# A change to a kernel

A Trainium2 kernel in raw Bass. Each change is traced through the code before it is run; then its result is given, and at the end why.

## The inputs

From the reference program:

~~~python
D_MODEL = 2048
BATCH = 1
SEQ = 256
DEPTH = 1
N_MEM = 256
NORM_EPS = 1e-6
SSD_WIDTH = D_MODEL // 2
SSD_HEAD_DIM = 64
SSD_HEADS = SSD_WIDTH // SSD_HEAD_DIM
SSD_GROUPS = 2
SSD_HEADS_PER_GROUP = SSD_HEADS // SSD_GROUPS
SSD_STATE = 128
SSD_CONV = 4
SSD_CHUNK = 128
SSD_CONV_DIM = SSD_WIDTH + 2 * SSD_GROUPS * SSD_STATE
SSD_IN = SSD_WIDTH + SSD_CONV_DIM + SSD_HEADS
RWKV_WIDTH = D_MODEL - SSD_WIDTH
RWKV_HEAD_DIM = 64
RWKV_HEADS = RWKV_WIDTH // RWKV_HEAD_DIM
RWKV_DECAY_RANK = 96
RWKV_AAA_RANK = 96
RWKV_GATE_RANK = 256
RWKV_IN = 3 * RWKV_WIDTH + RWKV_DECAY_RANK + RWKV_AAA_RANK + RWKV_GATE_RANK
RWKV_LN_EPS = 64e-5
MIX_WIDTH = SSD_WIDTH + RWKV_WIDTH
D_IN = SSD_IN + RWKV_IN
XATTN_HEADS = 4
XATTN_HEAD_DIM = D_MODEL // XATTN_HEADS
D_FF = 4 * D_MODEL
GRID_W = 64
CTX_LEN = 256
D_MIX = D_MODEL
HEAD_DIM = 128
NA_WIDTH = D_MIX // 2
NA_HEADS = NA_WIDTH // HEAD_DIM
NA_KH = 8
NA_KW = 16
FN_WIDTH = D_MIX // 4
FN_GROUPS = 4
HY_ORDER = 2
HY_BANDS = 16
def setup_inputs(seed=0):
    out = dict(first_inputs(seed))
    for name, value in second_inputs(seed + 1).items():
        if name != "x":
            out[name + "_2"] = value
    return out
def setup_inputs(seed=0):
    import zlib
    import numpy as np
    out = dict(_drawn_inputs(seed))
    spreads = {}
    factors = {'norm_mix_g': 2.709,
     'ssd_conv_b': 6.753,
     'ssd_norm_g': 4.999,
     'rwkv_w2': 7.308,
     'rwkv_a0': 4.184,
     'rwkv_k_k': 4.581,
     'rwkv_k_a': 3.123,
     'rwkv_ln_w': 8.0,
     'rwkv_ln_b': 8.0,
     'norm_x_g': 8.0,
     'norm_mem_g': 8.0,
     'norm_ffn_g': 3.398,
     'final_norm_g': 2.852,
     'norm1_g_2': 8.0,
     'norm2_g_2': 21.844,
     'na_rpb_2': 64.0,
     'hy_conv_b_2': 40.078,
     'hy_b1_2': 7.274,
     'hy_b2_2': 8.0,
     'hy_freq_2': 8.0,
     'hy_bias_2': 8.0,
     'mix_norm_g_2': 35.392,
     'ffn_conv_b_2': 24.304,
     'final_norm_g_2': 20.679}
    for name, (base, spread) in spreads.items():
        noise = np.random.default_rng([zlib.crc32(name.encode()), seed]).standard_normal(out[name].shape)
        drawn = base * np.exp(spread * noise) if base else spread * noise
        out[name] = jnp.asarray(drawn.astype(out[name].dtype))
    for name, factor in factors.items():
        out[name] = (out[name] * factor).astype(out[name].dtype)
    return out
~~~

## The kernel

This version passes the check below. Parts that the changes do not touch are left out, as marked.

~~~python
from contextlib import ExitStack
from itertools import accumulate, islice
import concourse.bass as bass
from concourse import mybir
F32 = mybir.dt.float32
F32R = mybir.dt.float32r
ACT = mybir.ActivationFunctionType
ALU = mybir.AluOpType
AX_X = mybir.AxisListType.X
ADD, SUB, MUL, MAX, MIN = ALU.add, ALU.subtract, ALU.mult, ALU.max, ALU.min
P = 128
T = 256
# ... lines 13 to 29 left out
COLS = [("norm_mix_g", 16), ("conv_w", 48), ("conv_b", 12), ("ssd_g", 8), ("ssd_d", 8), ("dt_bias", 1),
# ... lines 31 to 34 left out
        ("hy_b2", 1), ("hy_freq", 1), ("one", 1), ("eps6", 1), ("eps64", 1), ("zero", 1)]
MATS = ["ident", "ones", "bones"]
MATS1 = ["cm", "l1", "t1", "t2", "t4", "t8", "t16", "t32", "strict", "incl"]
def offsets(items):
    out, at = {}, 0
# ... lines 40 to 43 left out
class Count:
    def __init__(self, sem, by):
        self.sem, self.by, self.n, self.points, self.total = sem, by, 0, {}, 0
    def up(self, *points):
        self.n += self.by
        for point in points:
            self.points[point] = self.n
        return self.sem, self.by
    def at(self, *point):
        return self.sem, self.points.get(point[0] if len(point) == 1 else point, self.by)
    def now(self):
        return self.sem, self.n
    def end(self):
        return self.sem, max(self.total, self.by)
# ... lines 58 to 118 left out
def weave(main, extra, per, times=1):
# ... lines 120 to 135 left out
def build(nc, A_, out):
    top = ExitStack()
    with top:
# ... lines 139 to 144 left out
        def scope(side="left"):
# ... lines 146 to 148 left out
        PSUM = top.enter_context(nc.psum_tensor("psum", [P, 8, 512], F32))
# ... lines 150 to 156 left out
        MT = new("mats", [P, len(MATS) * P])
# ... lines 158 to 161 left out
        ident, ones, bones = (MT[:, i * P:(i + 1) * P] for i in range(3))
# ... lines 163 to 194 left out
        rk, new = scope("right")
# ... lines 196 to 218 left out
        LD, CC, IC, KK, RT = (new(n, [P, 4, T]) for n in ("rld", "rc", "ric", "rkk", "rrt"))
        BT, KT, VT, AT = (new(n, [P, 2, 512]) for n in ("rbt", "rkt", "rvt", "rat"))
        LA, MB, MK, XI = (new(n, [P, 2, 512]) for n in ("rla", "rmb", "rmk", "rxt"))
# ... lines 222 to 228 left out
        SQR, RN, KM = (t[:, :, :].rearrange("p a n -> p (a n)").rearrange("p (j t) -> p j t", t=T) for t in (LA, MB, MK))
        B2, K2R = SQR, KM
        G2 = CC[:, :, :].rearrange("p a t -> p (a t)").rearrange("p (k n) -> p k n", k=2)
        M1C = M1[:, 0:len(MATS1) * P].rearrange("p (i t) -> p i t", t=P)
        mask = {n: M1C[:, i, 0:64] for i, n in enumerate(["eye"] + MATS1[1:])}
# ... lines 234 to 236 left out
        xt, new = scope("right")
        XT = new("xt", [P, 16, T])
        r0, new = scope("right")
# ... lines 240 to 254 left out
        r1, new = scope("right")
# ... lines 256 to 302 left out
        GP = new("gp", [P, 4, T + 2])
# ... lines 304 to 308 left out
        def col(name, j=0, rows=P):
            return PK[0:rows, off[name] + j:off[name] + j + 1]
# ... lines 311 to 316 left out
        fn, spt, ssd, mem, rw, mx = (Stage(count, n) for n in ("fnorm", "spec", "ssd", "mem", "rwkv", "mix"))
        res, xat, ctx, ff1, sn = (Stage(count, n) for n in ("res", "xattn", "ctx", "ffn1", "norm2"))
        inn, nat, hyn, fou, mgd, ff2 = (Stage(count, n) for n in ("inner", "na", "hyena", "fourier", "merged", "ffn2"))
# ... lines 320 to 323 left out
        d_xt, d_kx, d_cx, d_ms, d_df, d_fc, d_sp, d_out = (landing(n) for n in ("xt", "kx", "cx", "ms", "df", "fc", "sp", "out"))
# ... lines 325 to 330 left out
        def plan(name, w, k0, kt, spans, by, together=1):
            PL[name] = []
            for group in [spans[:together]] + [[span] for span in spans[together:]]:
                ck = min(CS // group[0][1], 4)
                ids = [[] for _ in group]
                for (c0, n), mine in zip(group, ids):
                    PL[name].append((len(blocks_made), c0, n, mine))
                    blocks_made.append(by)
                for k in range(0, kt, ck):
                    m = min(ck, kt - k)
                    for (c0, n), mine in zip(group, ids):
# ... lines 342 to 370 left out
        made(plan("xo", "xattn_wo", 0, 16, cols(0, 2048, 256), "v", 2))
# ... lines 372 to 394 left out
        def landed(e, i):
            e.wait_ge(w_in[i % NR].sem, 16 * (i // NR + 1))
# ... lines 397 to 481 left out
        def gemm_wide_p(e, blocks, X, need, carry=None, each_k=False):
            for i, bi, ci, g, n, k0, m, ids in in_order(blocks):
# ... lines 484 to 491 left out
                for j, kk in [(j, kk) for kk in range(m) for j in range(nt)] if singly else [(j, kk) for j in range(nt) for kk in range(m)]:
# ... lines 493 to 496 left out
                    e.matmul(both_of(g, j), w_hi[:, kk, s:s + 128], X[:, k, :], start=k == 0, stop=False, skip_group_check=True)
                    x = e.matmul(first_of(g, j), w_lo[:, kk, s:s + 128], X[:, k, 0:T], start=False, stop=last, skip_group_check=True)
# ... lines 499 to 559 left out
        def ada_first_v(e):
            e.wait_ge(*d_mt.at("all"))
            e.reduce_max(CB[:, :], ident.rearrange("p (c r) -> p r c", r=32)[:, 0:2, :], AX_X).then_inc(*ada.v.up("comb"))
# ... lines 563 to 660 left out
        def norm_a(e, s, src, tmp, rs, n_eps, H, gain=None, shift=None, need=None):
            if need:
                need(e)
            e.activation(tmp[:, 0:4, :], src[:, 0:4, :], ACT.Square).then_inc(*s.a.up(("sq", 0)))
            yield
            for g in range(1, 4):
                if g > 1:
                    e.wait_ge(*s.g.at("sum", g - 1))
                e.activation(tmp[:, 4:8, :], src[:, 4 * g:4 * g + 4, :], ACT.Square).then_inc(*s.a.up(("sq", g)))
# ... lines 670 to 724 left out
        def norm_v(e, s, src, tmp, rs, H, L, gain, shift, free=None, gains=None):
# ... lines 726 to 737 left out
            yield from normed_v(e, s, src, tmp, rs, H, L, gain, shift)
        def normed_v(e, s, src, tmp, rs, H, L, gain, shift):
# ... lines 740 to 743 left out
            for g in range(4):
# ... lines 745 to 747 left out
                if shift:
                    x = e.tensor_tensor(t, src[:, 4 * g:4 * g + 4, :], bc(rs, 1, [P, 4, T]), MUL)
                else:
                    for j in range(4):
                        x = e.scalar_tensor_tensor(t[:, j, :], src[:, 4 * g + j, :], gain(4 * g + j), rs, MUL, MUL)
# ... lines 753 to 760 left out
        def sums_a(e, s, src, tmp, rs, rc=None, weight=None):
            e.activation(tmp[:, 0:4, :], src[:, 0:4, :], ACT.Square).then_inc(*s.a.up(("sq", 0)))
            yield weight
            for g in range(1, 4):
                if g > 1:
                    e.wait_ge(*s.g.at("sum", g - 1))
                e.activation(tmp[:, 4:8, :], src[:, 4 * g:4 * g + 4, :], ACT.Square).then_inc(*s.a.up(("sq", g)))
# ... lines 768 to 871 left out
        def spectrum_v(e):
            d = [HD[:, i, :] for i in range(3)]
            yield
            for layer, bias in enumerate(("hy_b1", "hy_b2")):
                e.wait_ge(*spt.p.at("layer", layer))
                e.tensor_scalar(d[0], PSUM[0:64, 6 + layer, 0:T], col(bias, rows=64), col("hy_freq", rows=64), ADD,
# ... lines 878 to 887 left out
                e.tensor_scalar(d[0], d[0], 3.1415925, -3.1415925, MIN, MAX).then_inc(*spt.v.up(("turned", layer)))
# ... lines 889 to 902 left out
        def spectrum_a(e):
            d = [HD[:, i, :] for i in range(3)]
            yield
            for layer in range(2):
                e.wait_ge(*spt.v.at("turned", layer))
# ... lines 908 to 943 left out
        def ssd_v(e):
# ... lines 945 to 956 left out
            e.tensor_scalar(d[0], d[0], col("dt_bias", rows=16), None, ADD).then_inc(*ssd.v.up())
# ... lines 958 to 977 left out
            for c in range(2):
                e.wait_ge(*ssd.p.at("xt", c))
# ... lines 980 to 985 left out
            for c in range(2):
# ... lines 987 to 992 left out
                for b in range(4, 8):
                    h4 = slice(4 * b - 16, 4 * b - 12)
# ... lines 995 to 1039 left out
        def ssd_a(e):
# ... lines 1041 to 1045 left out
            e.activation(d[2][:, 0:1], col("a_log", rows=16), ACT.Exp)
# ... lines 1047 to 1050 left out
            e.activation(d[1], d[1], ACT.Ln, bias=col("one", rows=16)).then_inc(*ssd.a.up("ln"))
# ... lines 1052 to 1058 left out
            for c in range(2):
# ... lines 1060 to 1063 left out
                for b in range(4, 8):
                    h4 = slice(4 * b - 16, 4 * b - 12)
# ... lines 1066 to 1091 left out
        def ssd_p(e):
# ... lines 1093 to 1099 left out
            for c in range(2):
                e.transpose(PSUM[:, 4, 32 * c:32 * c + 16], d[0][:, 128 * c:128 * c + 128], ident[0:16, 0:16])
                x = e.transpose(PSUM[:, 4, 32 * c + 16:32 * c + 32], CSR[:, 128 * c:128 * c + 128], ident[0:16, 0:16])
            x.then_inc(*ssd.p.up("dtt"))
            e.wait_ge(*ssd.a.at("xs", 3))
            for c in range(2):
                for g in range(2):
                    sl = slice(3 + 128 * c, 131 + 128 * c)
# ... lines 1108 to 1110 left out
            for g in range(2):
                x = e.transpose(PSUM[:, 6, g * 128:g * 128 + 128], XB[:, 8 + g, 3:131], ident)
# ... lines 1113 to 1115 left out
            for c in range(2):
# ... lines 1117 to 1120 left out
                for j in range(8):
                    x = e.transpose(PSUM[:, 4 + 2 * c + j // 4, (j % 4) * 128:(j % 4) * 128 + 128],
                                    XB[:, j, 3 + 128 * c:131 + 128 * c], ident)
                x.then_inc(*ssd.p.up(("xt", c)))
# ... lines 1125 to 1161 left out
            for b in range(4, 8):
                for j in (2 * b - 8, 2 * b - 7):
                    for c in range(2):
                        x = e.transpose(PSUM[:, b, (j % 2) * T + 128 * c:(j % 2) * T + 128 * c + 128],
                                        YK[:, c, 128 * j:128 * j + 128], ident)
                x.then_inc(*ssd.p.up(("yt", b)))
            yield
            for g in range(2):
                yield
                e.wait_ge(*ssd.a.at("zsq", g))
                for i in range(4):
                    x = e.matmul(PSUM[:, 4 + g, 0:T], ones, ZZ[:, 4 * g + i, :], start=i == 0, stop=i == 3)
                x.then_inc(*ssd.p.up(("ss", g)))
                yield
        def row(j):
            return (j + 2) % 28
        def UU(a, b):
            return RK[:, row(a):row(a) + b - a, 1:T + 1]
        def U(j):
            return RK[:, row(j), 1:T + 1]
        def two(b):
            return PSUM[:, b:b + 2, :].rearrange("p b (j t) -> p (b j) t", t=T)
        def flat(t):
            return t.rearrange("p a t -> p (a t)")
        LEVELS = (2, 4, 8, 16, 32)
        def m8(n):
            return bc(mask[n], 1, [P, 8, 64])
        def m24(n):
            return bc(bc(mask[n], 1, [P, 4, 64]), 1, [P, 2, 4, 64])
        def by8(t):
            return t.rearrange("p (h t) -> p h t", t=64)
        def by24(t):
# ... lines 1194 to 1199 stand in the diff
                self.key, self.b0, self.b1 = (hf, tq), 4 + 2 * tq, 5 + 2 * tq
                self.LT, self.LV = flat(KK[:, :, :])[:, c], flat(IC[:, :, :])[:, c]
                self.X = flat(RK[:, row(8 + 4 * hf):row(8 + 4 * hf) + 4, :])[:, c]
                self.Z, self.ML, self.XT = X4[:, tq, :], X4[:, 2 + tq, :], XI[:, tq, :]
                self.LA, self.MB, self.MK = LA[:, tq, :], MB[:, tq, :], MK[:, tq, :]
                self.A, self.B, self.K, self.V = AT[:, tq, :], BT[:, tq, :], KT[:, tq, :], VT[:, tq, :]
                self.W, self.Q, self.G, self.C = self.Z, self.ML, self.X, self.A
        def load_w2(e, hf):
            c = slice(512 * hf, 512 * hf + 512)
            e.dma_start(BT[0:96, 0, :], A_["rw2"][:, c]).then_inc(*d_w2.up())
            e.dma_start(KT[0:96, 0, :], A_["ra2"][:, c]).then_inc(*d_w2.up(("half", hf)))
        def mixing_g(e):
            e.tensor_tensor(M1C[:, 1:10, 0:64], M1C[:, 1:10, 0:64], M1C[:, 1:10, 64:128], ADD).then_inc(*rw.g.up())
            e.tensor_tensor(M1C[:, 0, 0:64], ident[:, 0:64], ident[:, 64:128], ADD).then_inc(*rw.g.up("masks"))
            for n in range(14):
                e.wait_ge(*ev_v.at("rwkv", 2 * n + 1))
                if n > 2:
                    e.wait_ge(*rw.v.at("mix", n - 3))
                e.tensor_tensor(RING[n % 3], RK[:, row(2 * n):row(2 * n) + 2, 0:T], UU(2 * n, 2 * n + 2), SUB).then_inc(*rw.g.up(("shift", n)))
        def half_g(e, hf):
            c0, p0 = 512 * hf, 4 * hf
            rr, kq = UU(p0, p0 + 4), UU(8 + p0, 12 + p0)
            pce = bc(PCE[:, :, :], 3, [P, 4, 4, 64])
            yield
            yield 0.5
            yield
# ... lines 1226 to 1237 left out
            e.tensor_tensor(IC[:, :, :], IC[:, :, :], KK[:, :, :], MUL).then_inc(*rw.g.up(("ick", hf)))
            yield
            e.wait_ge(*rw.v.at("b", hf))
            e.tensor_tensor(B2.rearrange("p j (n t) -> p j n t", t=64), IC[:, :, :].rearrange("p j (n t) -> p j n t", t=64), pce,
                            MUL).then_inc(*rw.g.up(("b2", hf)))
            e.wait_ge(*rw.v.at("kt", hf))
            e.tensor_tensor(K2R.rearrange("p j (n t) -> p j n t", t=64), CC[:, :, :].rearrange("p j (n t) -> p j n t", t=64), pce,
# ... lines 1245 to 1249 left out
            e.wait_ge(*rw.p.at("mk", hf, 1))
            e.dma_start(G2, A_["rg2"].rearrange("(k p) n -> p k n", p=P)[:, :, c0:c0 + 512]).then_inc(*d_g2.up(("half", hf)))
# ... lines 1252 to 1257 left out
            if hf:
                e.wait_ge(*rw.p.at("s3", 1))
                e.dma_start(XT[:, :, :], A_["x"]).then_inc(*d_xt.up("all"))
            yield f"half{hf}"
        def pair_g(e, hf, tq):
# ... lines 1263 to 1267 left out
            e.tensor_tensor(by8(t.ML), by8(t.LT), m8("t2"), MUL).then_inc(*rw.g.up(("ml", *t.key, 2)))
# ... lines 1269 to 1271 left out
            for s in LEVELS:
                yield 0.5
                if s < 32:
                    e.wait_ge(*rw.p.at("z", *t.key, s))
                    e.tensor_tensor(by8(t.ML), by8(t.LT), m8(f"t{2 * s}"), MUL).then_inc(*rw.g.up(("ml", *t.key, 2 * s)))
                yield 0.5
            e.tensor_tensor(EP[:, tq, :].rearrange("p (j c) -> p j c", c=64), bc(mask["eye"], 1, [P, 4, 64]),
# ... lines 1279 to 1291 left out
        def half_v(e, hf):
# ... lines 1293 to 1299 left out
            e.tensor_scalar(LD[:, :, :], LD[:, :, :], -0.6065306597126334, None, MUL).then_inc(*rw.v.up())
            e.wait_ge(*rw.v.now())
            for j in range(4):
                x = e.tensor_tensor_scan(CC[:, j, :], rm64, LD[:, j, :], 0.0, MUL, ADD)
# ... lines 1304 to 1306 left out
            e.tensor_tensor(LD[:, :, :], CC[:, :, :], LD[:, :, :], SUB).then_inc(*rw.v.up(("cum", hf)))
# ... lines 1308 to 1313 left out
            e.tensor_copy(PCE[:, :, :], RT[:, :, 63::64]).then_inc(*rw.v.up(("pce", hf)))
            yield 0.5
            e.wait_ge(*rw.v.at("pce", hf))
            e.tensor_tensor(RT[:, :, :], RT[:, :, :], rr, MUL).then_inc(*rw.v.up(("rt", hf)))
# ... lines 1318 to 1327 left out
            e.scalar_tensor_tensor(LD[:, :, :], LD[:, :, :], -1.0, KK[:, :, :], MUL, MUL).then_inc(*rw.v.up(("al", hf)))
# ... lines 1329 to 1331 left out
            e.tensor_tensor(IC[:, :, :], IC[:, :, :], CC[:, :, :], MUL).then_inc(*rw.v.up(("b", hf)))
            e.tensor_tensor(CC[:, :, :], CC[:, :, :], kq, MUL).then_inc(*rw.v.up(("kt", hf)))
# ... lines 1334 to 1344 left out
            e.wait_ge(*rw.p.at("y2", hf, 3))
            chunk_sum(e, 3, 5, hf)
            yield
            e.wait_ge(*rw.p.at("mu", hf))
            e.scalar_tensor_tensor(LD[:, :, :], two(4), -1.0 / 64, LD[:, :, :], MUL, ADD).then_inc(*rw.v.up(("centred", hf)))
            yield
            e.wait_ge(*rw.a.at("sd", hf))
            e.reciprocal(IC[:, :, :], IC[:, :, :]).then_inc(*rw.v.up())
            e.wait_ge(*rw.v.now())
            e.tensor_tensor(LD[:, :, :], LD[:, :, :], IC[:, :, :], MUL).then_inc(*rw.v.up(("normed", hf)))
            yield
            e.wait_ge(*rw.a.at("ln", hf))
            e.tensor_tensor(rr, rr, LD[:, :, :], ADD).then_inc(*rw.v.up())
            e.wait_ge(*rw.v.now())
            e.wait_ge(*rw.p.at("gate", hf))
            e.tensor_tensor(rr, rr, two(4), MUL).then_inc(*rw.v.up(("out", hf)))
            yield f"half{hf}"
        def chunk_sum(e, n, bank, hf):
            y = LD[:, :, 64 * n:64 * n + 64]
            e.wait_ge(*rw.a.at("y1", hf, n // 2))
            e.tensor_tensor(y, y, PSUM[:, bank, 0:T].rearrange("p (j t) -> p j t", t=64), ADD).then_inc(*rw.v.up(("y", hf, n)))
        def pair_v(e, hf, tq):
            t = Pair(hf, tq)
            yield 0.5
            yield 0.5
            e.wait_ge(*rw.g.at("masks"))
# ... lines 1371 to 1393 stand in the diff
                e.tensor_tensor(t.XT, t.XT, PSUM[:, t.b0, :], ADD).then_inc(*rw.v.up(("xt", *t.key, s)))
# ... lines 1395 to 1402 stand in the diff
            e.wait_ge(*rw.g.at("ep", *t.key))
            e.tensor_tensor(t.G[:, 0:T], PSUM[:, 4 + 2 * tq + cl, 0:T], EP[:, tq, :], ADD).then_inc(*rw.v.up(("g", *t.key)))
            for c in (0, 1) if tq else (1,):
                r = RT[:, :, 128 * tq + 64 * c:128 * tq + 64 * c + 64]
                x = e.tensor_tensor(r, r, PSUM[:, 4 + 2 * tq + c, T:512].rearrange("p (j t) -> p j t", t=64), ADD)
            x.then_inc(*rw.v.up(("ym", *t.key)))
            yield 0.5
            yield 0.5
        def mixing_a(e):
            e.wait_ge(*rw.v.at("mix", 13))
            e.activation(TW[:, :], RK[0:96, row(24), 1:T + 1], ACT.Tanh)
            e.activation(UU(26, 28), UU(26, 28), ACT.Sigmoid).then_inc(*rw.a.up("tw"))
        def half_a(e, hf):
            p0 = 4 * hf
            yield
            e.wait_ge(*rw.p.at("w2", hf))
            for j in range(4):
                x = e.activation(LD[:, j, :], two(4)[:, j, :], ACT.Sigmoid, bias=col("w0", p0 + j))
            x.then_inc(*rw.a.up(("ld", hf)))
            yield 0.5
            e.wait_ge(*rw.p.at("a2", hf))
            for j in range(4):
                x = e.activation(IC[:, j, :], two(6)[:, j, :], ACT.Sigmoid, bias=col("a0", p0 + j))
            x.then_inc(*rw.a.up(("ic", hf)))
            yield
            e.wait_ge(*rw.v.at("mix", 13))
# ... lines 1429 to 1436 left out
            for j in range(4):
                x = e.activation(KM[:, j, :], IC[:, j, :], ACT.Identity, scale=col("k_a", p0 + j), bias=OK[:, p0 + j:p0 + j + 1])
# ... lines 1439 to 1441 left out
            e.activation(LD[:, :, :], LD[:, :, :], ACT.Exp).then_inc(*rw.a.up(("eld", hf)))
            yield 0.5
            e.activation(RT[:, :, :], CC[:, :, :], ACT.Exp).then_inc(*rw.a.up(("rt", hf)))
            e.activation(CC[:, :, :], CC[:, :, :], ACT.Exp, scale=-1.0).then_inc(*rw.a.up(("ec", hf)))
# ... lines 1446 to 1462 left out
            e.activation(KK[:, :, :], LD[:, :, :], ACT.Square).then_inc(*rw.a.up(("vsq", hf)))
            yield
            e.wait_ge(*rw.p.at("var", hf))
            e.activation(IC[:, :, :], two(6), ACT.Sqrt, bias=col("eps64"), scale=1.0 / 64).then_inc(*rw.a.up(("sd", hf)))
            e.wait_ge(*rw.v.at("normed", hf))
            for j in range(4):
                x = e.activation(LD[:, j, :], LD[:, j, :], ACT.Identity, scale=col("ln_w", p0 + j), bias=col("ln_b", p0 + j))
            x.then_inc(*rw.a.up(("ln", hf)))
            yield
            yield f"half{hf}"
        def pair_a(e, hf, tq):
            t = Pair(hf, tq)
            e.wait_ge(*rw.p.at("at", *t.key))
            e.activation(t.A, PSUM[:, t.b0, :], ACT.Copy)
            e.wait_ge(*rw.p.at("vt", *t.key))
            e.activation(t.V, PSUM[:, t.b1, :], ACT.Copy).then_inc(*rw.a.up(("vt", *t.key)))
            yield 0.5
            e.wait_ge(*rw.p.at("bt", *t.key))
            e.activation(t.B, PSUM[:, t.b0, :], ACT.Copy)
            e.wait_ge(*rw.p.at("kt", *t.key))
            e.activation(t.K, PSUM[:, t.b1, :], ACT.Copy).then_inc(*rw.a.up(("kt", *t.key)))
            yield 0.5
            e.wait_ge(*rw.p.at("x", *t.key))
            e.activation(by24(t.LT), both_banks(tq, 0), ACT.Copy).then_inc(*rw.a.up(("lt", *t.key)))
            yield 0.5
            yield 0.5
# ... lines 1489 to 1499 stand in the diff
            e.activation(t.C.rearrange("p (b n) -> p b n", b=2), PSUM[:, t.b0:t.b0 + 2, 0:T], ACT.Copy).then_inc(*rw.a.up(("c", *t.key)))
            e.activation(LD[:, :, 128 * tq:128 * tq + 128].rearrange("p j (b t) -> p b j t", b=2), both_banks(tq, 1),
                         ACT.Copy).then_inc(*rw.a.up(("y1", *t.key)))
            yield 0.5
        def half_p(e, hf):
            p0 = 4 * hf
            yield
            e.wait_ge(*d_w2.at("half", hf))
            e.wait_ge(*rw.a.at("tw"))
            e.wait_ge(*rw.v.at("mix", 13))
            if hf:
                e.wait_ge(*rw.v.at("out", 0))
            for j in range(4):
                x = e.matmul(two(4)[:, j, :], BT[0:96, 0, 128 * j:128 * j + 128], TW[:, :], start=True, stop=True)
            x.then_inc(*rw.p.up(("w2", hf)))
            for j in range(4):
                x = e.matmul(two(6)[:, j, :], KT[0:96, 0, 128 * j:128 * j + 128], RK[0:96, row(25), 1:T + 1], start=True, stop=True)
            x.then_inc(*rw.p.up(("a2", hf)))
            yield 0.5
            yield
            yield 0.5
            yield 0.5
            yield
            e.wait_ge(*rw.a.at("sq", hf))
            for j in range(4):
# ... lines 1525 to 1541 left out
            for n, key in ((1, "s2"), (2, "s3")):
                if n == 1:
                    e.wait_ge(*rw.a.at("y1", hf, 1))
                    e.wait_ge(*rw.v.at("ym", hf, 1))
                else:
                    e.wait_ge(*rw.v.at("s2", hf))
                for h in range(8):
                    q, j = h % 2, h // 2
                    x = e.matmul(PSUM[64 * q:64 * q + 64, 2 + 2 * n, 64 * j:64 * j + 64], cell(pairs[n // 2].G, q, 64 * j),
                                 cell(states[n], q, 64 * j), start=True, stop=True)
                x.then_inc(*rw.p.up((key, hf)))
                with_state(e, hf, n, 3 + 2 * n, states[n])
                yield
            e.wait_ge(*rw.v.at("s3", hf))
            e.wait_ge(*rw.v.at("y", hf, 1))
            with_state(e, hf, 3, 5, states[3])
            yield
            e.wait_ge(*rw.v.at("y", hf, 3))
            for j in range(4):
                x = e.matmul(two(4)[:, j, :], bones, LD[:, j, :], start=True, stop=True)
            x.then_inc(*rw.p.up(("mu", hf)))
            yield
            e.wait_ge(*rw.a.at("vsq", hf))
            for j in range(4):
                x = e.matmul(two(6)[:, j, :], bones, KK[:, j, :], start=True, stop=True)
            x.then_inc(*rw.p.up(("var", hf)))
            yield
            e.wait_ge(*d_g2.at("half", hf))
            for j in range(4):
                for k in range(2):
                    x = e.matmul(two(4)[:, j, :], G2[:, k, 128 * j:128 * j + 128], U(26 + k), start=k == 0, stop=k == 1)
            x.then_inc(*rw.p.up(("gate", hf)))
# ... lines 1574 to 1581 stand in the diff
                x = e.matmul(PSUM[64 * q:64 * q + 64, bank, 64 * j:64 * j + 64], cell(state, q, 64 * j),
                             RT[64 * q:64 * q + 64, j, 64 * n:64 * n + 64], start=True, stop=True)
            x.then_inc(*rw.p.up(("y2", hf, n)))
        def pair_p(e, hf, tq):
            t = Pair(hf, tq)
# ... lines 1587 to 1609 stand in the diff
                    for h in range(8):
                        q, j = h % 2, h // 2
                        for c in chunks_of:
                            x = e.matmul(PSUM[64 * q:64 * q + 64, b0 + c, T * half + 64 * j:T * half + 64 * j + 64],
                                         cell(left, c, left_at(h)), cell(right, c, right_at(h)), stop=n == len(terms) - 1,
                                         start=len(terms) == 1 or half == 0 and n == 0 and j == 0, skip_group_check=True)
                return x
            natural = lambda h: 64 * h
# ... lines 1618 to 1624 stand in the diff
            e.wait_ge(*rw.g.at("b2", hf))
            turned(b0, B2, "bt")
            e.wait_ge(*rw.g.at("k2", hf))
            turned(b1, K2R, "kt")
            yield 0.5
            e.wait_ge(*rw.a.at("kt", *key))
            inner(0, IC, LD)
            inner(1, LD, IC).then_inc(*rw.p.up(("x", *key)))
            yield 0.5
            e.wait_ge(*rw.a.at("lt", *key))
            e.wait_ge(*rw.v.at("xm", *key))
            inner(0, CC, LD)
# ... lines 1637 to 1674 stand in the diff
        def xk_evac_v(e, g, q, t, what):
            e.wait_ge(*mm.at("tile", g, q))
            if t > 3:
                e.wait_ge(*d_stg[t % 4].at("kx", t - 4))
            e.tensor_tensor(stage(t), tile_of(g, q), RS2, MUL).then_inc(*ev_v.up((what, g), ("kx", t)))
        def xk_store_a(e, t):
            e.wait_ge(*ev_v.at("kx", t))
            e.dma_start(KXD[:, t, :], stage(t)).then_inc(*d_stg[t % 4].up(("kx", t)))
        def xv_evac_a(e, g, r, bi, n, what):
            u = 2 * bi + r
            e.wait_ge(*mm.at("tile", g, r))
            e.wait_ge(*(d_stg[u % 4].at("vx", u - 4) if u > 3 else d_stg[u].at("kx", 12 + u)))
            e.activation(stage(u), tok_tile(g, r, n), ACT.Copy, scale=RC2[:, 2 * r:2 * r + 1]).then_inc(*ev_a.up((what, g)))
            e.wait_ge(*ev_a.now())
            e.dma_start(VXD[:, r, n * bi:n * bi + n], stage(u)).then_inc(*d_stg[u % 4].up(("vx", u), "all"))
        def mixed_of(g):
            return YS[:, 4 * g:4 * g + 4, :] if g < 2 else UU(4 * g - 8, 4 * g - 4)
        def mix_a(e, g):
            e.wait_ge(*mm.at("chunk", PL["xv"][-1][3][g][0]))
            if g > 1:
                e.wait_ge(*rw.v.at("out", g - 2))
            e.activation(HH[:, 4 * g:4 * g + 4, :], mixed_of(g), ACT.Copy).then_inc(*mx.a.up(("hi", g)))
        def mix_v(e, g):
            e.wait_ge(*mx.a.at("hi", g))
            e.tensor_tensor(HL[:, 4 * g:4 * g + 4, :], mixed_of(g), HH[:, 4 * g:4 * g + 4, :].bitcast(F32), SUB).then_inc(*mx.v.up(("lo", g)))
        def add_v(e, name, g, q, t, what, scale=None):
            e.wait_ge(*mm.at("tile", g, q))
            for n, half in enumerate((second_of(g, q), first_of(g, q))):
                if n:
                    e.wait_ge(*ev_v.now())
                if scale is None:
                    x = e.tensor_tensor(XT[:, t, :], half, XT[:, t, :], ADD)
                else:
                    x = e.scalar_tensor_tensor(XT[:, t, :], half, scale(t), XT[:, t, :], MUL, ADD)
                x.then_inc(*(ev_v.up((what, g), ("x", name, t)) if n else ev_v.up()))
        def first_part_v(e, g, q, t, what):
            e.wait_ge(*mm.at("tile", g, q))
            e.scalar_tensor_tensor(XT[:, t, :], tile_of(g, q), MOD[:, 32 + t, 0:1], XT[:, t, :], MUL, ADD).then_inc(*ev_v.up((what, g)))
        def squares_a(e, name, t, acc, sq, key, gain=None):
# ... lines 1714 to 1716 left out
            e.activation(acc if t == 0 else sq[:, t % 2, :], XT[:, t, :], ACT.Square,
# ... lines 1718 to 1724 left out
        def operand_a(e, name, t, gain):
            e.activation(GH[:, t, :], XT[:, t, :], ACT.Copy, scale=col(gain, t)).then_inc(*res.a.up(("hi", name, t)))
        def operand_v(e, name, t, gain):
            e.wait_ge(*res.a.at("hi", name, t))
            e.scalar_tensor_tensor(GL[:, t, :], XT[:, t, :], col(gain, t), GH[:, t, :].bitcast(F32), MUL,
# ... lines 1730 to 1733 left out
        def factor_p(e, name, acc, bank=4, key="acc"):
# ... lines 1735 to 1749 left out
        def xhead_p(e, hd):
# ... lines 1751 to 1763 left out
            for st in range(2):
# ... lines 1765 to 1767 left out
                for m in range(2):
                    x = e.transpose(PSUM[:, 4 + st, 128 * m:128 * m + 128], p[:, 128 * m:128 * m + 128], ident)
# ... lines 1770 to 1838 left out
        def up_evac_v(e, i, g, q, t, what):
# ... lines 1840 to 1842 left out
            if i == 0 and t == 0:
                e.wait_ge(*res.v.at("rs", "xo"))
            e.wait_ge(*ev_v.now())
            e.scalar_tensor_tensor(r, r, 0.0, RS[:, 0, :], MAX, MUL).then_inc(*ev_v.up(("up", i, t)))
# ... lines 1847 to 1855 left out
        def up_post_a(e, i, t):
            r = RB[:, t % 4, :]
            if t == 0:
                product_done(e, f"dn{i - 1}" if i else "xo")
# ... lines 1860 to 1892 left out
        def inner_v(e):
# ... lines 1894 to 1909 left out
            yield from normed_v(e, inn, XT, TM, RS[:, 1, :], GH, GL, None, True)
            for j in range(16):
                x = e.scalar_tensor_tensor(XT[:, j, :], XT[:, j, :], col("final_g", j), rx, MUL, MUL)
# ... lines 1913 to 1915 left out
        def k2_evac_a(e, half, g, q, t, what):
            e.wait_ge(*mm.at("tile", g, q))
            e.activation(K2[:, t, T * half:T * half + T], tile_of(g, q), ACT.Copy).then_inc(*ev_a.up((what, g), ("k2", half)))
        def v2_evac_a(e, half, g, r, bi, n, what):
            e.wait_ge(*mm.at("tile", g, r))
            e.activation(V2[:, 2 * half + r, n * bi:n * bi + n], tok_tile(g, r, n), ACT.Copy).then_inc(*ev_a.up((what, g), ("v2", half)))
# ... lines 1922 to 1944 left out
        def na_p(e, h):
# ... lines 1946 to 1958 left out
            for u in (2 * h, 2 * h + 1):
# ... lines 1960 to 1963 left out
                for k in range(4):
                    x = e.transpose(PSUM[:, 5, 128 * k:128 * k + 128], p[:, 128 * k:128 * k + 128], ident)
# ... lines 1966 to 2167 left out
        def hyena_p(e):
            yield from idle(4)
            for o in range(2):
# ... lines 2171 to 2174 left out
                for tq in range(2):
                    for j in range(4):
                        x = e.transpose(PSUM[:, 4 + tq, 128 * j:128 * j + 128], HY[:, j, 1 + 128 * tq:129 + 128 * tq], ident)
# ... lines 2178 to 2219 left out
        def second_v(e, lo_to):
            i0 = PL["ga0"][0][3][0][0]
            def one(j):
                e.scalar_tensor_tensor(TMA[:, j, :], XT[:, j, :], gain2(j), RSA[:, 0, :], MUL, MUL).then_inc(*sn.v.up(("t", j)))
# ... lines 2224 to 2227 left out
            def four(g):
                if g > 1:
                    e.wait_ge(*(sn.v.at("lo1", 3) if g == 2 else sn.v.at("lo", g - 2)))
                e.tensor_tensor(tmp2(g), XT[:, 4 * g:4 * g + 4, :], bc(RSA[:, 0, :], 1, [P, 4, T]), MUL).then_inc(*sn.v.up(("scaled", g)))
# ... lines 2232 to 2238 left out
            one(0)
            one(1)
            low_one(0)
            one(2)
            low_one(1)
            one(3)
# ... lines 2245 to 2273 left out
        def gate_post_v(e, i, t):
            gt = 11 * i + t
            b = CV[:, t % 2, :]
            src = GP[:, t % 4, :]
# ... lines 2278 to 2281 left out
            e.tensor_scalar(b, src[:, 2:T + 2], col("ff_cw", 88 + gt), None, MUL).then_inc(*ff2.v.up())
            e.wait_ge(*ff2.v.now())
            e.scalar_tensor_tensor(b, src[:, 1:T + 1], col("ff_cw", 44 + gt), b, MUL, ADD).then_inc(*ff2.v.up())
            e.wait_ge(*ff2.v.now())
            e.scalar_tensor_tensor(b, src[:, 0:T], col("ff_cw", gt), b, MUL, ADD).then_inc(*ff2.v.up(("conv", gt)))
# ... lines 2287 to 2317 left out
        def sync(e):
# ... lines 2319 to 2326 left out
            for j in range(3, 16, 4):
                e.wait_ge(*sn.v.at("final", j))
                e.dma_start(out[:, j - 3:j + 1, :], XT[:, j - 3:j + 1, :]).then_inc(*d_out.up())
            e.wait_ge(*d_out.end())
        def tensor(e):
# ... lines 2332 to 2342 left out
            side.beside(weave(gemm_tok_p(e, PL["xv"], [(HH, HL, slice(0, 128)), (HH, HL, slice(128, 256))], lambda e, k: None),
# ... lines 2344 to 2357 left out
            side.beside(gemm_wide_p(e, PL["xo"][0:2], HX, lambda e, k: e.wait_ge(*xat.v.at("o", 4 * (k // 4) + 3))), 2.0)
            side.rest()
            for _ in gemm_wide_p(e, PL["xo"][2:], HX, lambda e, k: None):
                pass
            side = Side(idle(6), norm_p(e, ctx, TM, lambda e: e.wait_ge(*res.a.at("rt", "xo"))))
            extra = mod_p(e, "ada2", ACM, WA)
            for i in range(4):
# ... lines 2365 to 2367 left out
                side.beside(weave(gemm_wide_p(e, PL[f"up{i}"], GX, lambda e, k: None if i else e.wait_ge(*res.v.at("lo", "xo", k)),
                                              (lambda e, ci: ci == 3 and factor_p(e, "xo", ACC[:, :])) if i == 0 else None),
# ... lines 2370 to 2383 left out
            made(weave(gemm_tok_p(e, PL["v2c"], [(CH, CL, slice(0, 128)), (CH, CL, slice(128, 256))], lambda e, k: None), extra, WC))
            made(weave(gemm_p(e, PL["k2x"], [(GH, GL)], lambda e, k: e.wait_ge(*inn.v.at("lo", k // 4))), extra, WC))
            made(weave(gemm_tok_p(e, PL["v2x"], [(GH, GL, slice(0, 128)), (GH, GL, slice(128, 256))], lambda e, k: None), extra, WC))
# ... lines 2387 to 2419 left out
        def vector(e):
# ... lines 2421 to 2457 left out
            side.beside(stream(e, lo_to, 2, PL["xo"][0:2], lambda e, g, q, t, what: add_v(e, "xo", g, q, t, what)), 2.0)
            side.rest()
            product_done(e, "xq")
            def xo_first(e, ci):
                if ci < 4:
                    operand_v(e, "xo", ci, "norm_ffn_g")
            for _ in stream(e, lo_to, 2, PL["xo"][2:], lambda e, g, q, t, what: add_v(e, "xo", g, q, 4 + t, what),
                            lambda e, t: operand_v(e, "xo", 4 + t, "norm_ffn_g"), xo_first):
                pass
            def xo_carry(e, ci):
                if ci < 2:
                    operand_v(e, "xo", 14 + ci, "norm_ffn_g")
                if ci == 3:
                    factor_v(e, "xo", RS[:, 0, :])
# ... lines 2472 to 2532 left out
            for j in range(16):
                x = e.scalar_tensor_tensor(XT[:, j, :], XT[:, j, :], col("final_g2", j), RSA[:, 0, :], MUL, MUL)
                if j % 4 == 3:
                    x.then_inc(*sn.v.up(("final", j)))
        def scalar(e):
# ... lines 2538 to 2576 left out
            side.beside(stream(e, hi_to, 3, PL["xo"][0:2]), 2.0)
            side.rest()
            product_done(e, "xq")
            for _ in stream(e, hi_to, 3, PL["xo"][2:], None, lambda e, t: next_a(e, "xo", 4 + t, "norm_ffn_g"),
                            lambda e, ci: ci < 4 and next_a(e, "xo", ci, "norm_ffn_g")):
                pass
            def xo_carry(e, ci):
                if ci < 2:
                    next_a(e, "xo", 14 + ci, "norm_ffn_g")
                if ci == 3:
                    factor_a(e, "xo", RS[:, 0, :])
# ... lines 2588 to 2659 left out
        def gpsimd(e):
# ... lines 2661 to 2690 left out
            for t in range(16):
                squares_g(e, "xo", t, ACC[:, :], SQ2, "acc")
# ... lines 2693 to 2739 left out
def _layout(inp):
# ... lines 2741 to 2755 left out
    one = np.ones((128, 1), f)
    parts = {
# ... lines 2758 to 2767 left out
        "hy_b2": padded(a["hy_b2_2"]), "hy_freq": padded(a["hy_freq_2"]), "one": one, "eps6": one * f(1e-6),
        "eps64": one * f(64e-5), "zero": np.zeros((128, 1), f),
# ... lines 2770 to 2773 left out
    d["mats"] = np.concatenate([np.eye(128), np.ones((128, 128)), (r // 64 == c // 64)], axis=1).astype(f)
    def level(t, u, s):
        return (t // (2 * s) == u // (2 * s)) & (t // s % 2 == 1) & (u // s % 2 == 0)
    same = r // 64 == c // 64
# ... lines 2778 to 2782 left out
    d["sel"] = np.repeat(np.eye(16), 128, axis=1).astype(f)
# ... lines 2784 to 2789 left out
    th = np.pi * np.outer(t, 2 * k + 1) / 512.0
# ... lines 2791 to 2795 left out
    cl, sl = np.cos(w * (np.outer(t, t) % 256)), np.sin(w * (np.outer(t, t) % 256))
    q = np.arange(128)
    cd, sd = (fn(2 * np.pi / 128 * (np.outer(q, q) % 128)) for fn in (np.cos, np.sin))
# ... lines 2799 to 2813 left out
    row, cc = t // 64, t % 64
# ... lines 2815 to 2838 left out
~~~

## The check

Each version is built for the chip and then run in the instruction-level simulator with its race detector on. The run must end, and the outputs must be finite and agree with the reference within bounds. A version can fail by a data race, a semaphore race, a deadlock, NaN or inf, wrong values, a read of memory that it has not written, or a refusal by the build. The simulator fills memory that was never written with NaN and refuses most reads of bytes that still belong to an earlier tile.

## Change 1, to the kernel above

~~~diff
--- before.py
+++ after.py
@@ -1194,6 +1194,8 @@
             return t.rearrange("p (b j t) -> p b j t", b=2, t=64)
         def both_banks(tq, half):
             return PSUM[:, 4 + 2 * tq:6 + 2 * tq, T * half:T * half + T].rearrange("p b (j t) -> p b j t", t=64)
+        def both_parities(t, half):
+            return PSUM[:, t.b0:t.b0 + 2, T * half:T * half + T].rearrange("p b (q r) -> p b q r", q=2)
         class Pair:
             def __init__(self, hf, tq):
                 c = slice(512 * tq, 512 * tq + 512)
@@ -1371,23 +1373,20 @@
             e.wait_ge(*rw.p.at("x", *t.key))
             e.wait_ge(*rw.a.at("lt", *t.key))
             e.tensor_tensor(by24(t.X), both_banks(tq, 1), m24("l1"), MUL).then_inc(*rw.v.up(("xm", *t.key)))
-            e.tensor_tensor(by8(t.XT), by8(t.LT), m8("t1"), MUL).then_inc(*rw.v.up())
-            e.wait_ge(rw.v.sem, rw.v.n - 1)
+            e.wait_ge(*rw.v.now())
             e.tensor_tensor(by8(t.X), by8(t.X), m8("eye"), ADD).then_inc(*rw.v.up(("x", *t.key, 1)))
-            e.wait_ge(rw.v.sem, rw.v.n - 1)
-            e.tensor_tensor(by8(t.XT), by8(t.XT), m8("eye"), ADD).then_inc(*rw.v.up(("xt", *t.key, 1)))
             yield 0.5
             e.wait_ge(*rw.p.at("mb", *t.key))
             e.tensor_tensor(by24(t.LA), both_banks(tq, 0), m24("strict"), MUL).then_inc(*rw.v.up(("la", *t.key)))
             e.tensor_tensor(by24(t.MB), both_banks(tq, 1), m24("incl"), MUL).then_inc(*rw.v.up(("mb", *t.key)))
             yield 0.5
             e.wait_ge(*rw.p.at("mk", *t.key))
+            e.tensor_tensor(by24(t.XT), both_banks(tq, 1), m24("t1"), MUL).then_inc(*rw.v.up())
             e.tensor_tensor(by24(t.MK), both_banks(tq, 0), m24("incl"), MUL).then_inc(*rw.v.up(("mk", *t.key)))
+            e.wait_ge(rw.v.sem, rw.v.n - 1)
+            e.tensor_tensor(by8(t.XT), by8(t.XT), m8("eye"), ADD).then_inc(*rw.v.up(("xt", *t.key, 1)))
             yield 0.5
             for s in LEVELS:
-                if s == 2:
-                    e.wait_ge(*rw.p.at("lv", *t.key))
-                    e.tensor_copy(t.LV, PSUM[:, t.b1, :]).then_inc(*rw.v.up(("lv", *t.key)))
                 yield 0.5
                 e.wait_ge(*rw.p.at("zx", *t.key, s))
                 e.wait_ge(*rw.v.at("xt", *t.key, s // 2))
@@ -1395,8 +1394,6 @@
                 if s < 32:
                     e.tensor_tensor(t.X, t.X, PSUM[:, t.b1, :], ADD).then_inc(*rw.v.up(("x", *t.key, s)))
                 yield 0.5
-            e.wait_ge(*rw.p.at("w", *t.key))
-            e.tensor_copy(t.W, PSUM[:, t.b1, :]).then_inc(*rw.v.up(("w", *t.key)))
             yield 0.5
             cl = 1 - tq
             e.wait_ge(*rw.p.at("ym", *t.key))
@@ -1489,11 +1486,14 @@
             yield 0.5
             for s in LEVELS:
                 e.wait_ge(*rw.p.at("z", *t.key, s))
-                e.activation(t.Z, PSUM[:, t.b0, :], ACT.Copy).then_inc(*rw.a.up(("z", *t.key, s)))
+                e.activation(crossed(t.Z), both_parities(t, 0), ACT.Copy).then_inc(*rw.a.up(("z", *t.key, s)))
+                if s == 2:
+                    e.activation(crossed(t.LV), both_parities(t, 1), ACT.Copy).then_inc(*rw.a.up(("lv", *t.key)))
                 yield 0.5
                 yield 0.5
-            e.wait_ge(*rw.p.at("q", *t.key))
-            e.activation(t.Q, PSUM[:, t.b0, :], ACT.Copy).then_inc(*rw.a.up(("q", *t.key)))
+            e.wait_ge(*rw.p.at("qw", *t.key))
+            e.activation(crossed(t.Q), both_parities(t, 0), ACT.Copy)
+            e.activation(crossed(t.W), both_parities(t, 1), ACT.Copy).then_inc(*rw.a.up(("qw", *t.key)))
             yield 0.5
             yield 0.5
             e.wait_ge(*rw.p.at("y1", *t.key))
@@ -1574,8 +1574,11 @@
             yield f"half{hf}"
         def cell(t, r, c):
             return t[64 * r:64 * r + 64, c:c + 64]
+        ORDER = (0, 2, 1, 3)
         def slot(h):
-            return 256 * (h % 2) + 64 * (h // 2)
+            return 256 * (h % 2) + 64 * ORDER[h // 2]
+        def crossed(t):
+            return t.rearrange("p (q b r) -> p b q r", q=2, b=2)
         def with_state(e, hf, n, bank, state):
             for h in range(8):
                 q, j = h % 2, h // 2
@@ -1587,23 +1590,44 @@
             key, b0, b1 = t.key, t.b0, t.b1
             tsl = slice(128 * tq, 128 * tq + 128)
             vv = UU(16 + 4 * hf, 20 + 4 * hf)
-            def turned(b, src, name):
+            def turned(b, src, name, swapped=False):
                 for j in range(4):
-                    x = e.transpose(PSUM[:, b, 128 * j:128 * j + 128], src[:, j, tsl], ident)
+                    if swapped and j % 2:
+                        for c in range(2):
+                            ts = slice(128 * tq + 64 * c, 128 * tq + 64 * c + 64)
+                            x = e.matmul(PSUM[64 - 64 * c:128 - 64 * c, b, 128 * j:128 * j + 128], src[:, j, ts], ident, start=True,
+                                         stop=True)
+                    else:
+                        x = e.transpose(PSUM[:, b, 128 * j:128 * j + 128], src[:, j, tsl], ident)
                 x.then_inc(*rw.p.up((name, *key)))
-            def inner(half, left, right):
+            def inner(half, left, right, swapped=False):
                 for h in range(8):
                     q, j = h % 2, h // 2
+                    at = T * half + 64 * ORDER[j]
                     for c in range(2):
                         ts = slice(128 * tq + 64 * c, 128 * tq + 64 * c + 64)
-                        x = e.matmul(PSUM[64 * c:64 * c + 64, b0 + q, T * half + 64 * j:T * half + 64 * j + 64],
+                        o = 1 - c if swapped and j % 2 else c
+                        x = e.matmul(PSUM[64 * o:64 * o + 64, b0 + q, at:at + 64],
                                      left[64 * q:64 * q + 64, j, ts], right[64 * q:64 * q + 64, j, ts], start=True, stop=True)
                 return x
-            def within(b, left, left_at, right, right_at, out_at):
-                for h in range(8):
-                    for c in range(2):
-                        x = e.matmul(PSUM[64 * c:64 * c + 64, b, out_at(h):out_at(h) + 64], cell(left, c, left_at(h)),
-                                     cell(right, c, right_at(h)), start=True, stop=True)
+            def one(b, h, c, left, left_at, right, right_at, at, rows, out):
+                r, o = (c ^ rows, c ^ out) if h // 2 % 2 else (c, c)
+                return e.matmul(PSUM[64 * o:64 * o + 64, b, at:at + 64], cell(left, r, left_at(h)), cell(right, r, right_at(h)),
+                                start=True, stop=True)
+            def by_parity(half, left, left_at, right, right_at, rows, out):
+                for i in range(4):
+                    for b, j in ((0, i // 2 * 2), (1, i // 2 * 2 + 1)):
+                        q = i % 2
+                        for c in range(2):
+                            x = one(b0 + b, 2 * j + q, c, left, left_at, right, right_at, T * half + 128 * q + 64 * (j // 2), rows, out)
+                return x
+            def step_xt(h):
+                for c in range(2):
+                    x = one(b0, h, c, t.Z, slot, t.XT, slot, slot(h), 1, 1)
+                return x
+            def step_x(h):
+                for c in range(2):
+                    x = one(b1, h, c, t.XT, slot, t.Z, slot, slot(h), 1, 0)
                 return x
             def outer(half, terms, chunks_of):
                 for n, (left, left_at, right, right_at) in enumerate(terms):
@@ -1618,7 +1642,7 @@
             if tq == 1:
                 e.wait_ge(*rw.v.at("bo", hf))
             e.wait_ge(*rw.v.at("al", hf))
-            turned(b0, LD, "at")
+            turned(b0, LD, "at", True)
             turned(b1, vv, "vt")
             yield 0.5
             e.wait_ge(*rw.a.at("vt", *key))
@@ -1637,38 +1661,47 @@
             inner(1, IC, RT).then_inc(*rw.p.up(("mb", *key)))
             yield 0.5
             e.wait_ge(*rw.v.at("mb", *key))
-            inner(0, CC, RT).then_inc(*rw.p.up(("mk", *key)))
+            inner(0, CC, RT)
+            inner(1, IC, LD, True).then_inc(*rw.p.up(("mk", *key)))
             yield 0.5
             for s in LEVELS:
                 e.wait_ge(*rw.g.at("ml", *key, s))
                 e.wait_ge(*rw.v.at("x", *key, s // 2))
                 if s == 2:
                     e.wait_ge(*rw.v.at("mk", *key))
-                within(b0, t.ML, slot, t.X, slot, slot).then_inc(*rw.p.up(("z", *key, s)))
+                x = by_parity(0, t.ML, slot, t.X, slot, 0, 1)
                 if s == 2:
-                    within(b1, t.LA, slot, t.V, natural, natural).then_inc(*rw.p.up(("lv", *key)))
+                    x = by_parity(1, t.LA, slot, t.V, natural, 0, 1)
+                x.then_inc(*rw.p.up(("z", *key, s)))
                 yield 0.5
                 e.wait_ge(*rw.a.at("z", *key, s))
                 e.wait_ge(*rw.v.at("xt", *key, s // 2))
                 if s == 2:
-                    e.wait_ge(*rw.v.at("lv", *key))
-                x = within(b0, t.Z, slot, t.XT, slot, slot)
+                    e.wait_ge(*rw.a.at("lv", *key))
                 if s < 32:
-                    x = within(b1, t.XT, slot, t.Z, slot, slot)
+                    for ha, hb in zip((0, 1, 4, 5), (2, 3, 6, 7)):
+                        step_xt(ha)
+                        step_x(hb)
+                    for h in (2, 3, 6, 7):
+                        step_xt(h)
+                    for h in (0, 1, 4, 5):
+                        x = step_x(h)
+                else:
+                    for h in range(8):
+                        x = step_xt(h)
                 x.then_inc(*rw.p.up(("zx", *key, s)))
                 yield 0.5
             e.wait_ge(*rw.v.at("xt", *key, 32))
-            within(b0, t.XT, slot, t.A, natural, natural).then_inc(*rw.p.up(("q", *key)))
-            within(b1, t.XT, slot, t.LV, natural, natural).then_inc(*rw.p.up(("w", *key)))
-            yield 0.5
-            e.wait_ge(*rw.a.at("q", *key))
-            e.wait_ge(*rw.v.at("w", *key))
-            outer(0, [(t.Q, natural, t.B, natural)], (1 - tq,))
-            outer(1, [(t.Q, natural, t.MB, slot)], (0, 1) if tq else (1,)).then_inc(*rw.p.up(("ym", *key)))
+            by_parity(0, t.XT, slot, t.A, natural, 1, 0)
+            by_parity(1, t.XT, slot, t.LV, slot, 1, 0).then_inc(*rw.p.up(("qw", *key)))
+            yield 0.5
+            e.wait_ge(*rw.a.at("qw", *key))
+            outer(0, [(t.Q, slot, t.B, natural)], (1 - tq,))
+            outer(1, [(t.Q, slot, t.MB, slot)], (0, 1) if tq else (1,)).then_inc(*rw.p.up(("ym", *key)))
             yield 0.5
             e.wait_ge(*rw.v.at("ym", *key))
-            outer(0, [(t.B, natural, t.W, natural), (t.K, natural, t.V, natural)], (0, 1)).then_inc(*rw.p.up(("c", *key)))
-            outer(1, [(t.W, natural, t.MB, slot), (t.V, natural, t.MK, slot)], (0, 1)).then_inc(*rw.p.up(("y1", *key)))
+            outer(0, [(t.B, natural, t.W, slot), (t.K, natural, t.V, natural)], (0, 1)).then_inc(*rw.p.up(("c", *key)))
+            outer(1, [(t.W, slot, t.MB, slot), (t.V, natural, t.MK, slot)], (0, 1)).then_inc(*rw.p.up(("y1", *key)))
             yield 0.5
         def stage(u):
             return STG[:, u % 4 // 2, T * (u % 2):T * (u % 2) + T]
~~~

### Trace

1. The hunks in order.
- `both_parities(t, half)`: view of banks b0, b0+1, 256 columns, as [p, b, q, 128].
- `pair_v`: the XT seed moves after `mk` and reads `both_banks(tq, 1)`. The LV copy and the W copy leave, with the waits on `rw.p` "lv" and "w".
- `pair_a`: Z, LV, Q and W are copied through `crossed`. New points are `rw.a` "lv" and "qw".
- `slot` gains `ORDER`; `crossed` is new.
- `pair_p` helpers: `turned` and `inner` gain `swapped`, and `inner` writes at `ORDER[j]`. `within` gives way to `one`, `by_parity`, `step_xt`, `step_x`.
- A is turned swapped.
- An extra `inner(1, IC, LD, True)`, new level loop, "qw", and `slot` for Q and W in `outer`.

2. Do the column layouts agree? `inner` puts head h=2j+q in bank b0+q at 64·ORDER[j]. `by24` maps this to 256q+64·ORDER[j], which is `slot(h)`.
`by_parity` writes bank b=j%2, column 128q+64(j//2). `crossed` sends (b,q,r) to 256q+128b+r, giving 256q+128(j%2)+64(j//2). For j=0,1,2,3 that is 0,128,64,192; 64·ORDER gives 0,128,64,192. Trips: i=0 gives heads 0,2; i=1 heads 1,3; i=2 heads 4,6; i=3 heads 5,7. All eight heads are covered, and Z, LV, Q, W all lie in slot layout.

3. Which chunk sits on which partition half? For even j, `one` uses r=o=c. For odd j, r=c^rows and o=c^out.
- X, ML (from LT), LA, V, B, K, MB, MK: unswapped.
- XT seed: `inner(..., True)` has o=1-c for odd j, so XT is swapped. A: for odd j, chunk c lands on partitions 64-64c, so it is swapped. `src.T @ ident` yields [64 tokens, 128 channels], the transpose of that chunk.
- Z: rows 0, out 1. It reads unswapped ML and X and is written swapped. LV likewise.
- `step_xt`: rows 1, out 1. It reads swapped Z and XT and adds to swapped XT.
- `step_x`: rows 1, out 0. It reads swapped, writes unswapped and adds to X.
- Q and W: rows 1, out 0. They read swapped XT, A, LV and come out unswapped, as `outer` needs with `cell(left, c, ...)`.
Every product pairs operands of the same chunk.

4. Does the new XT seed equal the old? Before, XT = LT·t1, and LT came from `inner(0, IC, LD)`. Now half 1 holds `inner(1, IC, LD, True)`, the same product swapped. The masks are folded by `M1C[:, 1:10, 0:64] + M1C[:, 1:10, 64:128]`. With `same = r // 64 == c // 64` and `level` depending on position within 2s ≤ 64, both partition halves carry the same pattern; the lines that build the masks are left out. `eye` is ident[:,0:64]+ident[:,64:128], the same on both halves.
Are IC and LD still intact? The added product is queued directly after `inner(0, CC, RT)`. Their later writers alias `t.LV` (IC) and the "y1" copy (LD). LV of this pair is written after `rw.p` "z", later than "mk". LV of the other pair is written in its level 2, after its own "z" matmuls. With stages interleaved by the yields, both "mk" stages precede both "z" stages on TensorE, as the old `inner(1, IC, RT)` one stage earlier already required of "mb". The interleaving code is left out. The Trainium skill, "PSUM — Partial Sum Buffer", states that matmuls start and complete in program order, so "z" implies both "mk".

5. Do row tiles collide in a bank? The Trainium skill, "PSUM — Partial Sum Buffer", warns that writes from different row tiles into one bank × quadrant raise a collision. The old `within` wrote rows 0 to partitions 0–63 and rows 64 to partitions 64–127 of one bank, so differing halves were safe. The question is whether one bank half receives both row tiles without a wait.
- `inner` swapped: bank b0+q always takes row tile q.
- `by_parity`: bank b0 takes even j, with r=o. Bank b0+1 takes odd j, with r=1-o for both (0,1) and (1,0). Each bank half has one row tile.
- `step_xt` into b0: r=o for every head.
- `step_x` into b1: heads 2,3,6,7 have r=1-o; heads 0,1,4,5 have r=o. Partitions 0–63 of b1 therefore take row tile 64 and later row tile 0.
Issue order: xt0,x2,xt1,x3,xt4,x6,xt5,x7, then xt2,xt3,xt6,xt7, then x0,x1,x4,x5. After x7 come eight matmuls into b0. x0 (c=0) uses row tile 0, output half 0. x7 c=0 used row 64, half 0. Between them xt2 c=0 has r=o=1 and c=1 has r=o=0, repeated four times. Every array tile in x0's position is reused several times after x7, and with in-order completion x7 ends before those do. The last x7 write is eight matmuls back, so real overlap is excluded by tile reuse. Whether the race detector credits this separation is not stated in the Trainium skill.
- Swapped `turned`: K=128 for all, so a single row tile.

6. Accumulation bits. All new matmuls have `start=True, stop=True` and overwrite; clearing bits leaves data intact. `outer` is unchanged and in its two-term calls clears with `half == 0 and n == 0 and j == 0` on each partition half.

7. PSUM handoffs.
- `inner(1, IC, LD, True)` overwrites half 1 after `rw.v.at("mb")`, the reader of that half.
- "z" at s=2 waits `rw.v` "mk". The XT read has its own earlier increment on the same counter, so the count at "mk" needs both.
- `wait_ge(rw.v.sem, rw.v.n - 1)` after two ups names the XT write, ahead of the eye add.
- "z" now writes both banks for s>2. It waits ("x", s//2), which follows the ("xt") increment, so both VectorE reads are counted.
- The step at s=2 waits `rw.a` "z" and "lv"; for s>2, "z" covers ScalarE's read of both banks.
- At s=32 only b0 is written; b1 was last read at ("x",16) and by the Z copy.
- "qw" waits ("xt",32). `outer` waits `rw.a` "qw". The Q copy carries no increment, but the W copy follows on the same strict FIFO queue, like the A/V pair.
- Both readers of the "z" and "qw" products are now ScalarE alone; the waits keep TensorE's writes and VectorE's reads in these banks apart from them.

8. SBUF aliases. W is Z and Q is ML. Their last readers are the s=32 matmuls, before "qw". GpSimd's last ML write, for s=32, precedes that "z". X's eye add waits `rw.v.now()`, the "xm" point. XT's first write follows `rw.p` "mk", after the previous half's matmuls. V, read by LV's product, landed at "vt".

9. Points. The removed `rw.p` "lv", "q", "w", `rw.v` "lv", "w" and `rw.a` "q" have no printed waiter left. ("xt",1) is raised in the "mk" stage and awaited later. Yield counts are unchanged, and no cycle appears.

10. Weighing. Layouts, swaps and waits agree. The riskiest new access is bank b1 taking both row tiles in `step_x`; the loop `for h in (2, 3, 6, 7): step_xt(h)` separates them. A bank conflict report there is the remaining possible failure. The forecast is a pass.

Verdict before the run: it passes the check (chance of passing: 72 in 100).

### Result

The version failed with a data race.

~~~text
PsumBankConflict: PSUM bank conflict (core 0): PE WRITE(psum) and the earlier PE WRITE(psum) both use PSUM bank 5, partitions 0-31, and nothing orders them: the earlier instruction is PE instruction #3227 and engine PE is only synchronized with PE instructions through #3148. PSUM collision: two Tensor Engine matmuls from different row tiles (stationary operands at SBUF partitions 64 and 0, tiling mode 64x64) write the same PSUM bank quadrant (partitions 0-63 and 0-63) without ordering. The PE array runs different row tiles of one tiling mode concurrently; on trn2 this is NRT error 1004 (PSUM_COLLISION) at 4 or more fp32 columns per matmul and silently wrong sums at 1-2 columns.
Prior Instruction I-5798 :  PE Matmult out=[dt.float32@psum_set+3008:[[4096, 64], [1, 64]]] in=[dt.float32@rx4_set+131520:[[2048, 64], [1, 64]], dt.float32@rxt_set+65984:[[1024, 64], [1, 64]]] start_tensor_calc=True stop_tensor_calc=True tile_size=(64, 64) tile_position=(64, 0) 
Current Instruction I-5808 :  PE Matmult out=[dt.float32@psum_set+2560:[[4096, 64], [1, 64]]] in=[dt.float32@rx4_set:[[2048, 64], [1, 64]], dt.float32@rxt_set:[[1024, 64], [1, 64]]] start_tensor_calc=True stop_tensor_calc=True tile_size=(64, 64) tile_position=(0, 0) 
  Fil
~~~

## Trying a fix

Step 5 found this pair. Earlier write: 3008 − 2560 = 448, `slot(7)`, row tile 64; current: `slot(0)`, row tile 0. Its reuse argument is no ordering: PE is synchronized only through #3148, before #3227. The second `step_x` group must wait for the first's completion.

~~~diff
--- before.py
+++ after.py
@@ -1682,7 +1682,9 @@
                     for ha, hb in zip((0, 1, 4, 5), (2, 3, 6, 7)):
                         step_xt(ha)
-                        step_x(hb)
+                        x = step_x(hb)
+                    x.then_inc(*rw.p.up())
                     for h in (2, 3, 6, 7):
                         step_xt(h)
+                    e.wait_ge(*rw.p.now())
                     for h in (0, 1, 4, 5):
                         x = step_x(h)
~~~

The increment on the last `step_x(hb)` follows every row-swapped write to `b1`; the wait before heads 0, 1, 4 and 5 then orders both partition halves. TensorE alone raises `rw.p` in the printed code, so the wait cannot deadlock, and later named points shift with `up`. The other row-tile changes pass through waits on ScalarE or VectorE. What remains is a later fault that the stop hid, such as a layout error or a left-out alias. Chance of passing: 83 in 100.

The patched version passed the check.

The run confirms that ordering the two `step_x` groups cures the fault and that the check reports no second one; the patched version was not run on a chip. The eight `step_xt` matmuls stay between increment and wait, so the change keeps all its products; the wait can hold back `step_x` of heads 0, 1, 4 and 5 and what TensorE issues after them. That the left-out lines neither raise `rw.p` from another engine nor bring two row tiles to one bank half unordered rests on the run alone.

## Why change 1 failed

The Trainium skill, "PSUM — Partial Sum Buffer", decides the case: different row tiles must not write one bank × quadrant at once, and software has to synchronize them. Before the change, `within` paired `cell(left, c, ...)` with output half c, so in the level steps each half of `b1` saw one row tile. After it, `step_x` reads row half c^1 for odd j and c for even j and writes output half c for both, so each half of `b1` takes two. A real overlap at 64 columns gives error 1004. Whether the intervening matmuls prevent it on a chip was not run.

The trace in hindsight. Step 5 found the exact pair, x7 c=0 and x0 c=0 in b1, then dismissed it: "The last x7 write is eight matmuls back, so real overlap is excluded by tile reuse." It assumed that reusing an array tile makes a matmul wait until earlier ones have finished writing PSUM. In-order start and end do not supply that: one matmul's drain can overlap the next one's fill.

The failing loop has no `then_inc` or `wait_ge` between `step_x(hb)` and `x = step_x(h)`; that should have decided the step. Step 10's claim that the `step_xt` loop "separates them" repeats the error.

To carry over. When a change alters which operand rows feed which output partitions of a bank, list the row tile for every bank and 32-partition quadrant. Where one quadrant receives two row tiles of one tiling mode, require an explicit TensorE drain between the two, or a TensorE increment on the earlier matmul, or on one issued after it, and a wait for it before the later one, made directly or through another engine's wait; matmuls issued in between are not an ordering.
